# HGRN-2 intra-chunk score block: zero-padded keys on GpSimd and a single masked copy per head

A Trainium2 kernel in Tile, reviewed for correctness before it was run.

## The reference

~~~python
import jax, jax.numpy as jnp
from jax import lax
import numpy as np
D_MODEL = 1024
BATCH = 1
SEQ = 512
DEPTH = 2
N_MIXERS = 2
N_ATT_LAYERS = (DEPTH + 1) // 2
N_HGRN_LAYERS = DEPTH // 2
FOX_HEADS = 16
FOX_HEAD_DIM = D_MODEL // FOX_HEADS
FOX_Q_BLOCK = 128
HGRN_EXPAND = 128
HGRN_HEADS = D_MODEL // HGRN_EXPAND
HGRN_DK = HGRN_EXPAND
HGRN_DV = D_MODEL // HGRN_HEADS
HGRN_CHUNK = 64
FFN_DIM = 2816
CONV_WIDTH = 3
RMS_EPS = 1e-6
kernel_name = "fox_hgrn2_convffn_hybrid"
def rmsnorm(x, g):
    x32 = x.astype(jnp.float32)
    y = x32 * lax.rsqrt(jnp.mean(x32 * x32, axis=-1, keepdims=True) + RMS_EPS)
    return (y * g.astype(jnp.float32)).astype(x.dtype)
def fox_mixer(h, w_in, b_f, w_out):
    B, S, D = h.shape
    H, hd, QB = FOX_HEADS, FOX_HEAD_DIM, FOX_Q_BLOCK
    nqb = S // QB
    proj = h @ w_in
    q, k, v, fl = jnp.split(proj, [D, 2 * D, 3 * D], axis=-1)
    logf = jax.nn.log_sigmoid((fl + b_f).astype(jnp.float32))
    c = jnp.cumsum(logf, axis=1).transpose(0, 2, 1)
    qb = q.reshape(B, nqb, QB, H, hd).transpose(1, 0, 3, 2, 4)
    k = k.reshape(B, S, H, hd).transpose(0, 2, 1, 3)
    v = v.reshape(B, S, H, hd).transpose(0, 2, 1, 3)
    cqb = c.reshape(B, H, nqb, QB).transpose(2, 0, 1, 3)
    starts = jnp.arange(nqb, dtype=jnp.int32) * QB
    s_pos = jnp.arange(S, dtype=jnp.int32)
    scale = 1.0 / np.sqrt(hd)
    def block(args):
        qi, cqi, st = args
        logits = jnp.einsum('bhqd,bhkd->bhqk', qi, k).astype(jnp.float32) * scale
        logits = logits + (cqi[..., :, None] - c[:, :, None, :])
        t_pos = st + jnp.arange(QB, dtype=jnp.int32)
        logits = jnp.where(s_pos[None, :] <= t_pos[:, None], logits, -jnp.inf)
        p = jax.nn.softmax(logits, axis=-1)
        return jnp.einsum('bhqk,bhkd->bhqd', p.astype(v.dtype), v)
    o = lax.map(block, (qb, cqb, starts))
    o = o.transpose(1, 0, 3, 2, 4).reshape(B, S, D)
    return o @ w_out
def hgrn2_mixer(h, w_in, lb, onorm_g, w_out):
    B, S, D = h.shape
    H, Dk, Dv, C = HGRN_HEADS, HGRN_DK, HGRN_DV, HGRN_CHUNK
    nc = S // C
    proj = h @ w_in
    q, fl, i, g = jnp.split(proj, 4, axis=-1)
    q = jax.nn.silu(q).astype(jnp.float32)
    f = lb + (1.0 - lb) * jax.nn.sigmoid(fl.astype(jnp.float32))
    k = 1.0 - f
    logf = jnp.log(f)
    def to_chunks(t, d):
        return t.reshape(B, nc, C, H, d).transpose(0, 3, 1, 2, 4)
    q, k, logf = to_chunks(q, Dk), to_chunks(k, Dk), to_chunks(logf, Dk)
    iv = to_chunks(i.astype(jnp.float32), Dv)
    b = jnp.cumsum(logf, axis=3)
    b_last = b[..., -1:, :]
    q_dec = q * jnp.exp(b)
    k_inv = k * jnp.exp(-b)
    k_state = k * jnp.exp(b_last - b)
    A = jnp.einsum('bhncd,bhnsd->bhncs', q_dec, k_inv)
    causal = jnp.tril(jnp.ones((C, C), dtype=bool))
    A = jnp.where(causal, A, 0.0)
    o_intra = jnp.einsum('bhncs,bhnsv->bhncv', A, iv)
    U = jnp.einsum('bhnsd,bhnsv->bhndv', k_state, iv)
    decay = jnp.exp(b_last[..., 0, :])
    def step(state, xs):
        dec, u = xs
        return dec[..., None] * state + u, state
    s0 = jnp.zeros((B, H, Dk, Dv), jnp.float32)
    _, s_prev = lax.scan(step, s0, (jnp.moveaxis(decay, 2, 0), jnp.moveaxis(U, 2, 0)))
    s_prev = jnp.moveaxis(s_prev, 0, 2)
    o = o_intra + jnp.einsum('bhncd,bhndv->bhncv', q_dec, s_prev)
    o = o.transpose(0, 2, 3, 1, 4).reshape(B, S, H, Dv)
    o = o * lax.rsqrt(jnp.mean(o * o, axis=-1, keepdims=True) + RMS_EPS)
    o = o * onorm_g.astype(jnp.float32).reshape(H, Dv)
    o = o.reshape(B, S, D).astype(h.dtype) * jax.nn.silu(g)
    return o @ w_out
def conv_ffn(h, w_up, conv_w, conv_b, w_down):
    S = h.shape[1]
    u = h @ w_up
    up = jnp.pad(u, ((0, 0), (CONV_WIDTH - 1, 0), (0, 0)))
    y = conv_b
    for j in range(CONV_WIDTH):
        y = y + conv_w[j] * up[:, j:j + S]
    gate, val = jnp.split(y, 2, axis=-1)
    return (jax.nn.silu(gate) * val) @ w_down
def setup_inputs(seed: int = 0) -> dict:
    key = jax.random.key(seed)
    ks = jax.random.split(key, 16)
    D, F = D_MODEL, FFN_DIM
    nrm = lambda k, shape, s: jax.random.normal(k, shape, jnp.float32) * s
    return {
        "x": nrm(ks[0], (BATCH, SEQ, D), 1.0),
        "att_norm_g": 1.0 + nrm(ks[1], (N_ATT_LAYERS, D), 0.02),
        "att_w_in": nrm(ks[2], (N_ATT_LAYERS, D, 3 * D + FOX_HEADS), D ** -0.5),
        "att_b_f": 3.0 + nrm(ks[3], (N_ATT_LAYERS, FOX_HEADS), 0.5),
        "att_w_out": nrm(ks[4], (N_ATT_LAYERS, D, D), D ** -0.5),
        "hgrn_norm_g": 1.0 + nrm(ks[5], (N_HGRN_LAYERS, D), 0.02),
        "hgrn_w_in": nrm(ks[6], (N_HGRN_LAYERS, D, 4 * D), D ** -0.5),
        "hgrn_lb_logits": nrm(ks[7], (DEPTH, D), 0.1),
        "hgrn_onorm_g": 1.0 + nrm(ks[8], (N_HGRN_LAYERS, D), 0.02),
        "hgrn_w_out": nrm(ks[9], (N_HGRN_LAYERS, D, D), D ** -0.5),
        "ffn_norm_g": 1.0 + nrm(ks[10], (DEPTH, D), 0.02),
        "ffn_w_up": nrm(ks[11], (DEPTH, D, 2 * F), D ** -0.5),
        "ffn_conv_w": nrm(ks[12], (DEPTH, CONV_WIDTH, 2 * F), CONV_WIDTH ** -0.5),
        "ffn_conv_b": nrm(ks[13], (DEPTH, 2 * F), 0.02),
        "ffn_w_down": nrm(ks[14], (DEPTH, F, D), F ** -0.5),
        "final_norm_g": 1.0 + nrm(ks[15], (D,), 0.02),
    }
def reference(x, att_norm_g, att_w_in, att_b_f, att_w_out, hgrn_norm_g, hgrn_w_in,
              hgrn_lb_logits, hgrn_onorm_g, hgrn_w_out, ffn_norm_g, ffn_w_up,
              ffn_conv_w, ffn_conv_b, ffn_w_down, final_norm_g):
    sm = jax.nn.softmax(hgrn_lb_logits.astype(jnp.float32), axis=0)
    lower_bounds = jnp.cumsum(sm, axis=0) - sm[0:1]
    for layer in range(DEPTH):
        j = layer // N_MIXERS
        if layer % N_MIXERS == 0:
            x = x + fox_mixer(rmsnorm(x, att_norm_g[j]), att_w_in[j], att_b_f[j], att_w_out[j])
        else:
            x = x + hgrn2_mixer(rmsnorm(x, hgrn_norm_g[j]), hgrn_w_in[j],
                                lower_bounds[layer], hgrn_onorm_g[j], hgrn_w_out[j])
        x = x + conv_ffn(rmsnorm(x, ffn_norm_g[layer]), ffn_w_up[layer], ffn_conv_w[layer],
                         ffn_conv_b[layer], ffn_w_down[layer])
    return rmsnorm(x, final_norm_g)
_first_inputs = setup_inputs
def setup_inputs(seed=0):
    import zlib
    import numpy as np
    out = dict(_first_inputs(seed))
    spreads = {}
    factors = {}
    for name, (base, spread) in spreads.items():
        noise = np.random.default_rng([zlib.crc32(name.encode()), seed]).standard_normal(out[name].shape)
        drawn = base * np.exp(spread * noise) if base else spread * noise
        out[name] = __import__('jax').numpy.asarray(drawn.astype(out[name].dtype))
    for name, factor in factors.items():
        out[name] = (out[name] * factor).astype(out[name].dtype)
    return out
_narrow_inputs = setup_inputs
def setup_inputs(seed=0):
    out = dict(_narrow_inputs(seed))
    wider = {'att_norm_g': 4.7,
     'hgrn_norm_g': 4.32,
     'hgrn_lb_logits': 9.69,
     'hgrn_onorm_g': 7.0,
     'ffn_norm_g': 3.04,
     'final_norm_g': 3.22}
    for name, times in wider.items():
        mean = out[name].mean()
        out[name] = (mean + times * (out[name] - mean)).astype(out[name].dtype)
    return out
_drawn_inputs = setup_inputs
def setup_inputs(seed=0):
    import zlib
    import numpy as np
    out = dict(_drawn_inputs(seed))
    spreads = {}
    factors = {}
    for name, (base, spread) in spreads.items():
        noise = np.random.default_rng([zlib.crc32(name.encode()), seed]).standard_normal(out[name].shape)
        drawn = base * np.exp(spread * noise) if base else spread * noise
        out[name] = __import__('jax').numpy.asarray(drawn.astype(out[name].dtype))
    for name, factor in factors.items():
        out[name] = (out[name] * factor).astype(out[name].dtype)
    return out
~~~

## The kernel before

This version passed the check below.

~~~python
from contextlib import ExitStack
import concourse.bass as bass
import concourse.tile as tile
from concourse import mybir
from concourse.masks import make_identity
from concourse._compat import with_exitstack
F32 = mybir.dt.float32
F32R = mybir.dt.float32r
U32 = mybir.dt.uint32
AF = mybir.ActivationFunctionType
ALU = mybir.AluOpType
AX = mybir.AxisListType
PSUM = bass.MemoryType.PSUM
P = 128
D = 1024
S = 512
NB = D // P
NT = S // P
HEADS = 16
HD = 64
FFN = 2816
NF = FFN // P
HH = 8
EPS = 1e-6
BIG = -1.0e30
G_ATT, G_HGRN, G_FFN, G_FIN, G_ON, G_LB = 0, 1, 2, 4, 5, 6
OFF = (0, 512, 1024, 896)
@with_exitstack
def trunk(ctx, tc, xT, gains, convs, bf, wqkv, wf, wo, wup, wdn, wh, wi, who, out):
    nc = tc.nc
    V, A, PE, G = nc.vector, nc.scalar, nc.tensor, nc.gpsimd
    cpool = ctx.enter_context(tc.tile_pool(name="cpool", bufs=1))
    wpool = ctx.enter_context(tc.tile_pool(name="wpool", bufs=4))
    xgpool = ctx.enter_context(tc.tile_pool(name="xgpool", bufs=1))
    ps = ctx.enter_context(tc.tile_pool(name="ps", bufs=3, space=PSUM))
    def bank(name):
        return ps.tile([P, S], F32, tag="b", name=name)
    def side(name):
        return ps.tile([P, S], F32, tag="s", name=name)
    def lbank(name):
        return ps.tile([P, S], F32, tag="lg", name=name, bufs=2)
    gn = cpool.tile([P, 8, NB], F32, name="gn")
    ident = cpool.tile([P, P], F32, name="ident")
    make_identity(nc, ident)
    ones = cpool.tile([P, P], F32, name="ones")
    G.memset(ones, 1.0)
    epst = cpool.tile([P, 1], F32, name="epst")
    G.memset(epst, EPS)
    def split(dst_h, dst_l, src):
        A.copy(dst_h, src)
        V.tensor_tensor(dst_l, src, dst_h.bitcast(F32), op=ALU.subtract)
    def chunk(ap, n, name):
        raw = wpool.tile([P, 1024], F32, tag="raw", name=f"raw_{name}", bufs=2)
        nc.sync.dma_start(raw[:, :n], ap)
        h = wpool.tile([P, 1024], F32R, tag="wh", name=f"wh_{name}")
        l = wpool.tile([P, 1024], F32R, tag="wl", name=f"wl_{name}")
        split(h[:, :n], l[:, :n], raw[:, :n])
        return h, l
    def flat(ap):
        return ap.rearrange("p a b -> p (a b)")
    def mm3(o, wh_, wl_, xh_, xl_, first, last):
        PE.matmul(o, wh_, xh_, start=first, stop=False)
        PE.matmul(o, wh_, xl_, start=False, stop=False)
        PE.matmul(o, wl_, xh_, start=False, stop=last)
    def proj(ap, xh, xl, name, kb=NB, bank=bank):
        o = bank(f"pj_{name}")
        for k0 in range(0, kb, 8):
            n = min(8, kb - k0)
            h, l = chunk(flat(ap[:, k0:k0 + n, :]), n * P, f"{name}_{k0}")
            for k in range(n):
                kk = k0 + k
                c = slice(k * P, (k + 1) * P)
                mm3(o, h[:, c], l[:, c], xh[kk], xl[kk], kk == 0, kk == kb - 1)
                yield
        return o
    def early(aps, xh, xl, name, *more):
        os_, ws = [], []
        def block(i, k):
            while xl[k] is None:
                yield
            (h, l), c = ws[i][k // 4], slice(k % 4 * P, (k % 4 + 1) * P)
            mm3(os_[i], h[:, c], l[:, c], xh[k], xl[k], k == 0, k == NB - 1)
            yield
        for i in range(3 + len(more)):
            if i < 3:
                os_.append(bank(f"pj_{name}{i}"))
                w = chunk(flat(aps[i]), 1024, f"{name}{i}")
                ws.append([[t[:, :512] for t in w], [t[:, 512:] for t in w]])
            else:
                bk, free = more[i - 3]
                while not free():
                    yield
                os_.append(bk(f"pj_{name}{i}"))
                raw = wpool.tile([P, 1024], F32, tag="raw", name=f"raw_{name}{i}", bufs=2)
                nc.sync.dma_start(raw, flat(aps[i]))
                w = [[xgpool.tile([P, S], F32R, tag=f"{t}{2 * i - 2 + j}", name=f"w{t}_{name}{i}{j}")
                      for t in ("xh", "xl")] for j in range(2)]
                for j in range(2):
                    split(*w[j], raw[:, j * 512:(j + 1) * 512])
                ws.append(w)
            for k in range(NB - 2):
                yield from block(i, k)
        for k in range(NB - 2, NB):
            for i in range(len(ws)):
                yield from block(i, k)
        return os_
    def finish(gen):
        while True:
            try:
                next(gen)
            except StopIteration as e:
                return e.value
    def conduct(main, *sides):
        value, t, alive = None, 0, True
        todo = [[0, g] for g in sides]
        while alive or todo:
            if alive:
                try:
                    next(main)
                except StopIteration as e:
                    value, alive = e.value, False
            t += 1
            for x in list(todo):
                while True:
                    due = x[0]
                    if not (due() if callable(due) else due <= t):
                        break
                    try:
                        r = next(x[1])
                    except StopIteration:
                        todo.remove(x)
                        break
                    x[0] = r if callable(r) else t + r
        return value
    def lnexp():
        tc.keep_in_program_order(A.preload_act_table_set("natural_log_exp_and_others"))
    class Norm:
        def __init__(self, gi, name):
            self.gi, self.name = gi, name
            self.xh, self.xl, self.acc = [None] * NB, [None] * NB, None
        def block(self, j, xj, sq=True):
            nm = f"{self.name}{j}"
            self.xh[j] = xgpool.tile([P, S], F32R, tag=f"xh{j}", name=f"xh_{nm}")
            self.xl[j] = xgpool.tile([P, S], F32R, tag=f"xl{j}", name=f"xl_{nm}")
            g = gn[:, self.gi, j:j + 1]
            A.activation(self.xh[j], xj, AF.Copy, scale=g)
            V.scalar_tensor_tensor(self.xl[j], xj, g, self.xh[j].bitcast(F32), op0=ALU.mult, op1=ALU.subtract)
            if sq:
                self.square(j, xj)
        def square(self, j, xj):
            nm = f"{self.name}{j}"
            if self.acc is None:
                self.acc = xgpool.tile([P, S], F32, tag="nacc", name=f"nacc_{self.name}", bufs=1)
                A.activation(self.acc, xj, AF.Square)
            else:
                sq = xgpool.tile([P, S], F32, tag="nsq", name=f"nsq_{nm}", bufs=2)
                A.activation(sq, xj, AF.Square)
                V.tensor_add(self.acc, self.acc, sq)
        def finish(self, load=True):
            t = side(f"nss_{self.name}")
            if load is None:
                PE.matmul(t, ones, self.acc, start=True, stop=True)
            else:
                h = xgpool.tile([P, S], F32R, tag="nsq", name=f"nsh_{self.name}", bufs=2)
                l = xgpool.tile([P, S], F32R, tag="nsq", name=f"nsl_{self.name}", bufs=2)
                split(h, l, self.acc)
                PE.matmul(t, onesr, h, start=True, stop=False)
                PE.matmul(t, onesr, l, start=False, stop=True)
            r = xgpool.tile([P, S], F32, tag="rstd", name=f"rstd_{self.name}", bufs=1)
            rsqrt(r, t, 1.0 / D, self.name, load)
            return r
    def rsqrt(r, ssq, scale, name, load=True):
        shp = list(r.shape)
        tag = "nsq" if shp[-1] == S else "rsc"
        y = xgpool.tile(shp, F32, tag=tag, name=f"rsy_{name}", bufs=2)
        if load:
            lnexp()
        A.activation(y, ssq, AF.Ln, scale=scale, bias=epst)
        A.activation(y, y, AF.Exp, scale=-0.5)
        a = xgpool.tile(shp, F32, tag=tag, name=f"rsa_{name}", bufs=2)
        V.tensor_scalar(a, ssq, scale, EPS, op0=ALU.mult, op1=ALU.add)
        V.tensor_mul(r, y, y)
        V.scalar_tensor_tensor(r, a, -0.5, r, op0=ALU.mult, op1=ALU.mult)
        V.scalar_tensor_tensor(r, r, 1.5, y, op0=ALU.add, op1=ALU.mult)
    oscope = ExitStack()
    opool = oscope.enter_context(tc.tile_pool(name="opool", bufs=1, side="right"))
    with tc.tile_pool(name="att", bufs=2, side="right") as ap_:
        def tmp(name, rows=P):
            return ap_.tile([rows, S], F32, tag="tmp", name=name, bufs=3)
        A.preload_act_table_set("natural_log_exp_and_others")
        norm = Norm(G_ATT, "a")
        xin = [opool.tile([P, S], F32, name=f"xin{j}", bufs=1, tag=f"oh{j}") for j in range(NB)]
        wst = [opool.tile([P, S], F32, name=f"wst{j}", bufs=1, tag=f"ol{j}") for j in range(6)]
        wqk = [[wpool.tile([P, 1024], F32R, tag=t, name=f"{t}_qk{w}") for t in ("wh", "wl")] for w in range(2)]
        pieces = ((0, 1), (1, 4), (4, 8))
        nc.sync.dma_start(gn, gains)
        nc.sync.dma_start(xin[0], xT[:, 0])
        for i, (a, b) in enumerate(pieces):
            for w in range(2):
                nc.sync.dma_start(wst[2 * i + w][:, :(b - a) * P], flat(wqkv[w * 8][:, a:b, :]))
            for j in range(max(a, 1), b):
                nc.sync.dma_start(xin[j], xT[:, j])
        oq, ok = bank("pj_q0"), bank("pj_k0")
        for j in range(NB):
            for i, (a, b) in enumerate(pieces):
                if j == a:
                    for w in range(2):
                        c = slice(a * P, b * P)
                        split(wqk[w][0][:, c], wqk[w][1][:, c], wst[2 * i + w][:, :(b - a) * P])
            norm.block(j, xin[j], sq=False)
            c = slice(j * P, (j + 1) * P)
            for o, (h, l) in zip((oq, ok), wqk):
                mm3(o, h[:, c], l[:, c], norm.xh[j], norm.xl[j], j == 0, j == NB - 1)
        xh, xl = norm.xh, norm.xl
        for j in range(NB):
            norm.square(j, xin[j])
        rstd = norm.finish(load=None)
        fraw = opool.tile([P, NB, HEADS], F32, name="fraw", bufs=1, tag="ol6")
        nc.sync.dma_start(fraw, wf)
        fwh = opool.tile([P, NB, HEADS], F32R, name="fwh", bufs=1, tag="ol7")
        fwl = ap_.tile([P, NB, HEADS], F32R, tag="tmp", name="fwl", bufs=3)
        ov = finish(proj(wqkv[16], xh, xl, "v0", bank=lbank))
        split(fwh, fwl, fraw)
        of = side("pj_wf")
        for k in range(NB):
            mm3(of[:HEADS], fwh[:, k], fwl[:, k], xh[k], xl[k], k == 0, k == NB - 1)
        cv = cpool.tile([P, 2, 2 * NF, 4], F32, name="cv")
        nc.gpsimd.dma_start(cv, convs)
        bft = cpool.tile([HEADS, 1], F32, name="bft")
        nc.gpsimd.dma_start(bft, bf)
        identr = cpool.tile([P, P], F32R, name="identr")
        V.tensor_copy(identr, ident)
        onesr = cpool.tile([P, P], F32R, name="onesr")
        V.tensor_copy(onesr, ones)
        st = []
        for i in range(4):
            t = {n: ap_.tile([P, S], F32R, name=f"{n}{i}", bufs=1) for n in ("KX", "QX", "KK", "QQ")}
            for n in ("KX", "QX"):
                G.memset(t[n][64:68].bitcast(F32), 1.0)
            st.append(t)
        maskw = ap_.tile([P, S], F32, name="maskw", bufs=1)
        G.memset(maskw, 0.0)
        G.affine_select(out=maskw[:, 384:512], in_=maskw[:, 384:512], pattern=[[-1, 128]],
                        compare_op=ALU.is_ge, fill=BIG, base=0, channel_multiplier=1)
        vst = []
        for i in range(2):
            vh = ap_.tile([P, NT, 192], F32R, name=f"vh{i}", bufs=1)
            vl = ap_.tile([P, NT, 192], F32R, name=f"vl{i}", bufs=1)
            G.memset(vh[:, :, 64:128].bitcast(F32), 1.0)
            G.memset(vl[:, :, 64:128].bitcast(F32), 0.0)
            vst.append((vh, vl))
        cc = ap_.tile([32 + HEADS, S], F32R, name="cc", bufs=1)
        ch, cl = cc[:HEADS], cc[32:]
        def forget():
            z, e = tmp("fz", HEADS), tmp("fe", HEADS)
            V.tensor_mul(z, of[:HEADS], rstd[:HEADS])
            V.tensor_scalar(z, z, bft, None, op0=ALU.add)
            V.scalar_tensor_tensor(e, z, -1.0, z, op0=ALU.mult, op1=ALU.max)
            A.activation(e, e, AF.Exp, scale=-1.0)
            A.activation(e, e, AF.Ln, bias=1.0)
            V.scalar_tensor_tensor(z, z, 0.0, e, op0=ALU.min, op1=ALU.subtract)
            m8 = tmp("m8", HEADS)
            G.memset(m8, 1.0)
            V.tensor_tensor_scan(e, m8, z, initial=0.0, op0=ALU.mult, op1=ALU.add)
            V.tensor_scalar(ch, e, -8.0, None, op0=ALU.mult)
            V.scalar_tensor_tensor(cl, e, -8.0, ch.bitcast(F32), op0=ALU.mult, op1=ALU.subtract)
        done = {"k": 0, "v": 0, "max": 0, "logits": 0, "out": 0}
        def qk(w, hp, o):
            nm = "qk"[w]
            t32 = tmp(f"{nm}32_{hp}")
            V.tensor_mul(t32, o, rstd)
            th = ap_.tile([P, S], F32R, tag="pth", name=f"{nm}h_{hp}", bufs=1)
            tl = ap_.tile([P, S], F32R, tag="ptl", name=f"{nm}l_{hp}", bufs=1)
            split(th, tl, t32)
            th, tl = th.bitcast(F32), tl.bitcast(F32)
            for e in range(2):
                r = slice(64 * e, 64 * e + 64)
                t = {n: a.bitcast(F32) for n, a in st[2 * (hp % 2) + e].items()}
                if w == 0:
                    nc.sync.dma_start(t["QX"][0:64], th[r])
                    nc.sync.dma_start(t["QQ"][0:64], tl[r])
                    nc.sync.dma_start(t["QQ"][64:128], th[r])
                else:
                    h = 2 * hp + e
                    nc.sync.dma_start(t["KX"][64:66], cc[h:h + 33:32].bitcast(F32))
                    nc.sync.dma_start(t["KX"][0:64], th[r])
                    nc.sync.dma_start(t["KK"][0:64], th[r])
                    nc.sync.dma_start(t["KK"][64:128], tl[r])
            done["k"] += w
        def values(hp, o):
            v32 = tmp(f"v32_{hp}")
            V.tensor_mul(v32, o, rstd)
            vh, vl = vst[hp % 2]
            tp = side(f"vT_{hp}")
            for i in range(NT):
                PE.transpose(tp[:, i * P:(i + 1) * P], v32[:, i * P:(i + 1) * P], ident)
            tpv = tp.rearrange("p (i e d) -> p i e d", e=2, d=64)
            vhv = vh.rearrange("p i (e d) -> p i e d", d=64)[:, :, 0::2, :]
            vlv = vl.rearrange("p i (e d) -> p i e d", d=64)[:, :, 0::2, :]
            A.copy(vhv, tpv)
            V.tensor_tensor(vlv, tpv, vhv.bitcast(F32), op=ALU.subtract)
            done["v"] += 1
        oh, ol = [None] * 8, [None] * 8
        queue = []
        def projections():
            for hp in range(8):
                for w, n in ((2, hp), (0, hp + 1), (1, hp + 1)):
                    if n == 8 or (hp == 0 and w == 2):
                        continue
                    while len(queue) == 3:
                        yield
                    bk = lbank if (hp, w) == (0, 0) else bank
                    o = yield from proj(wqkv[w * 8 + n], xh, xl, f"{'qkv'[w]}{n}", bank=bk)
                    queue.append((w, n, o))
            while queue:
                yield
            return (yield from early(wo, oh, ol, "wo", (side, lambda: done["max"] == 8),
                                         (lbank, lambda: done["logits"] == 8)))
        def operands():
            qk(0, 0, oq)
            forget()
            qk(1, 0, ok)
            values(0, ov)
            for hp in range(8):
                for w, n in ((2, hp), (0, hp + 1), (1, hp + 1)):
                    if n == 8 or (hp == 0 and w == 2):
                        continue
                    yield lambda: queue and done["out"] >= n - 1
                    w_, n_, o = queue.pop(0)
                    if w == 2:
                        values(n, o)
                    else:
                        qk(w, n, o)
        def maxima():
            for hp in range(8):
                yield lambda: done["k"] > hp
                yield 4
                tt = [st[2 * (hp % 2)], st[2 * (hp % 2) + 1]]
                mx = ap_.tile([P, NT, 2], F32, tag="mx", name=f"mx_{hp}")
                for e in range(2):
                    t = tt[e]
                    for i in range(NT):
                        n = P * (i + 1)
                        lp = side(f"mxp_{hp}_{e}_{i}")
                        PE.matmul(lp[:, :n], t["QX"][0:66, i * P:(i + 1) * P], t["KX"][0:66, :n],
                                  start=True, stop=True)
                        V.tensor_tensor_reduce(out=lp[:, :n], in0=lp[:, :n], in1=maskw[:, 512 - n:512], scale=1.0,
                                               scalar=-3.0e38, op0=ALU.add, op1=ALU.max,
                                               accum_out=mx[:, i, e:e + 1])
                        yield 0
                rr = ap_.tile([P, NT, 4], F32R, tag="rr", name=f"rr_{hp}")
                V.tensor_scalar(rr[:, :, 0::2], mx, -1.0, None, op0=ALU.mult)
                V.scalar_tensor_tensor(rr[:, :, 1::2], mx, -1.0, rr[:, :, 0::2].bitcast(F32),
                                       op0=ALU.mult, op1=ALU.subtract)
                yield 2
                rp = side(f"rp_{hp}")
                for i in range(NT):
                    PE.matmul(rp[0:4, i * P:(i + 1) * P], rr[:, i], identr, start=True, stop=True)
                rrow = ap_.tile([4, S], F32R, tag="rrow", name=f"rrow_{hp}", bufs=1)
                V.tensor_copy(rrow, rp[0:4])
                for e in range(2):
                    nc.sync.dma_start(tt[e]["QX"][66:68].bitcast(F32), rrow[2 * e:2 * e + 2].bitcast(F32))
                done["max"] += 1
        def attend():
            for hp in range(8):
                yield lambda: done["max"] > hp and done["v"] > hp
                yield 5
                tt = [st[2 * (hp % 2)], st[2 * (hp % 2) + 1]]
                vh, vl = vst[hp % 2]
                parts = {}
                def logits(key, *blocks):
                    nm = f"{hp}_{key}"
                    lg = lbank(f"lg_{nm}")
                    w = 0
                    for e, j, c in blocks:
                        n = S - P * j
                        reg = lg[:, c:c + n]
                        js = slice(j * P, (j + 1) * P)
                        t = tt[e]
                        PE.matmul(reg, t["KK"][:, js], t["QQ"][:, j * P:], start=True, stop=False)
                        PE.matmul(reg, t["KX"][0:68, js], t["QX"][0:68, j * P:], start=False, stop=True)
                    pt = ap_.tile([P, S], F32, tag="pt", name=f"pt_{nm}", bufs=2)
                    A.activation(pt, lg, AF.Exp, scale=0.125)
                    for e, j, c in blocks:
                        G.affine_select(out=pt[:, c:c + P], in_=pt[:, c:c + P], pattern=[[1, P]],
                                        compare_op=ALU.is_ge, fill=0.0, base=0, channel_multiplier=-1)
                    ph = ap_.tile([P, S], F32R, tag="ph", name=f"ph_{nm}", bufs=3)
                    pl = ap_.tile([P, S], F32R, tag="pl", name=f"pl_{nm}", bufs=3)
                    split(ph, pl, pt)
                    for e, j, c in blocks:
                        parts[e, j] = ph, pl, c
                def weigh(o, e, js):
                    cs = slice(64 * e, 64 * e + P)
                    for j in js:
                        ph, pl, c = parts[e, j]
                        s_ = slice(c, c + S - P * j)
                        oo = o[:, j * P:]
                        PE.matmul(oo, vh[:, j, cs], ph[:, s_], start=j == 0, stop=False)
                        PE.matmul(oo, vl[:, j, cs], ph[:, s_], start=False, stop=False)
                        PE.matmul(oo, vh[:, j, cs], pl[:, s_], start=False, stop=j == 2)
                dn = ap_.tile([P, S], F32, tag="dn", name=f"dn_{hp}", bufs=1)
                o32 = ap_.tile([P, S], F32, tag="o32", name=f"o32_{hp}", bufs=1)
                def evacuate(o, e):
                    a, b = slice(64 * e, 64 * e + 64), slice(64 - 64 * e, 128 - 64 * e)
                    A.copy(dn[a], o[b])
                    A.copy(o32[a], o[a])
                logits("a0", (0, 0, 0))
                yield 3
                logits("a1", (0, 1, 0), (0, 3, 384))
                yield 3
                logits("c", (0, 2, 0), (1, 2, 256))
                yield 3
                oa = side(f"pv_{hp}_0")
                weigh(oa, 0, (0,))
                logits("b0", (1, 0, 0))
                yield 2
                weigh(oa, 0, (1, 3))
                logits("b1", (1, 1, 0), (1, 3, 384))
                done["logits"] += 1
                yield 3
                weigh(oa, 0, (2,))
                evacuate(oa, 0)
                ob = side(f"pv_{hp}_1")
                weigh(ob, 1, (0,))
                yield 2
                weigh(ob, 1, (1, 3, 2))
                evacuate(ob, 1)
                rc = tmp(f"rc_{hp}")
                A.activation(rc, dn, AF.Ln)
                A.activation(rc, rc, AF.Exp, scale=-1.0)
                V.tensor_mul(dn, dn, rc)
                V.scalar_tensor_tensor(rc, dn, 2.0, rc, op0=ALU.subtract, op1=ALU.mult, reverse0=True)
                V.tensor_mul(o32, o32, rc)
                oh[hp] = opool.tile([P, S], F32R, tag=f"oh{hp}", name=f"oh{hp}", bufs=1)
                ol[hp] = opool.tile([P, S], F32R, tag=f"ol{hp}", name=f"ol{hp}", bufs=1)
                split(oh[hp], ol[hp], o32)
                done["out"] += 1
        begun = conduct(projections(), operands(), maxima(), attend())
    xpool = ctx.enter_context(tc.tile_pool(name="xpool", bufs=1))
    norm = Norm(G_FFN, "f0")
    xr = []
    for d in range(NB):
        x = xpool.tile([P, S], F32, name=f"x{d}", bufs=1)
        nc.sync.dma_start(x, xT[:, d])
        xr.append(x)
    for d in range(NB):
        o = begun[d] if d < len(begun) else finish(proj(wo[d], oh, ol, f"wo{d}"))
        V.tensor_add(xr[d], o, xr[d])
        norm.block(d, xr[d])
    oscope.close()
    def ffn(layer, norm, down):
        xh, xl = norm.xh, norm.xl
        with tc.tile_pool(name=f"ffn{layer}", bufs=2, side="right") as fp:
            us = []
            for i in range(4):
                u = fp.tile([P, S + 2], F32, name=f"us{i}", bufs=1)
                G.memset(u[:, 0:2], 0.0)
                us.append(u)
            gh, gl = [], []
            rstd = None
            for f in range(NF):
                ys = []
                for w in range(2):
                    c = w * NF + f
                    o = finish(proj(wup[layer, c], xh, xl, f"up{layer}_{c}"))
                    if rstd is None:
                        rstd = norm.finish(load=layer == 1)
                    u = us[(2 * f + w) % 4]
                    V.tensor_mul(u[:, 2:], o, rstd)
                    k = lambda i: cv[:, layer, c, i:i + 1]
                    y = fp.tile([P, S], F32, tag="y", name=f"y{layer}_{c}", bufs=3)
                    A.activation(y, u[:, 2:], AF.Identity, scale=k(2), bias=k(3))
                    V.scalar_tensor_tensor(y, u[:, 1:S + 1], k(1), y, op0=ALU.mult, op1=ALU.add)
                    V.scalar_tensor_tensor(y, u[:, 0:S], k(0), y, op0=ALU.mult, op1=ALU.add)
                    ys.append(y)
                A.activation(ys[0], ys[0], AF.Silu)
                V.tensor_mul(ys[0], ys[0], ys[1])
                a = fp.tile([P, S], F32R, name=f"gh{f}", bufs=1)
                b = fp.tile([P, S], F32R, name=f"gl{f}", bufs=1)
                split(a, b, ys[0])
                gh.append(a)
                gl.append(b)
            down(gh, gl)
    nh = Norm(G_HGRN, "h")
    def down0(gh, gl):
        for d in range(NB):
            o = finish(proj(wdn[0, d], gh, gl, f"dn0_{d}", kb=NF))
            V.tensor_add(xr[d], o, xr[d])
            nh.block(d, xr[d])
    ffn(0, norm, down0)
    with tc.tile_pool(name="hg", bufs=2, side="right") as hp_:
        xh, xl = nh.xh, nh.xl
        def tmp(name):
            return hp_.tile([P, S], F32, tag="tmp", name=name, bufs=8)
        lb = hp_.tile([P, NB], F32, name="lb", bufs=1)
        oml = hp_.tile([P, NB], F32, name="oml", bufs=1)
        e0 = hp_.tile([P, NB], F32, name="e0", bufs=1)
        e1 = hp_.tile([P, NB], F32, name="e1", bufs=1)
        l0, l1 = gn[:, G_LB], gn[:, G_LB + 1]
        V.tensor_tensor(lb, l0, l1, op=ALU.max)
        V.tensor_sub(e0, l0, lb)
        V.tensor_sub(e1, l1, lb)
        A.activation(e0, e0, AF.Exp)
        A.activation(e1, e1, AF.Exp)
        V.tensor_add(lb, e0, e1)
        V.reciprocal(lb, lb)
        V.tensor_mul(e0, e0, lb)
        V.tensor_mul(e1, e1, lb)
        V.tensor_add(lb, e0, e1)
        V.tensor_sub(lb, lb, e0)
        V.tensor_scalar(oml, lb, -1.0, 1.0, op0=ALU.mult, op1=ALU.add)
        rst = hp_.tile([P, S], F32, name="rst", bufs=1)
        G.memset(rst, 1.0)
        G.memset(rst[:, 0::P], 0.0)
        cm = hp_.tile([P, NT, P], F32, name="cm", bufs=1)
        G.memset(cm, 1.0)
        for i in range(NT):
            G.affine_select(out=cm[:, i], in_=cm[:, i], pattern=[[1, P]], compare_op=ALU.is_ge, fill=0.0,
                            base=0, channel_multiplier=-1)
        ats = []
        for i in range(2):
            t = hp_.tile([P, S], F32, name=f"at{i}", bufs=1)
            G.memset(t, 0.0)
            ats.append(t)
        rcol = hp_.tile([P, NT], F32, name="rcol", bufs=1)
        yh, yl = [None] * HH, [None] * HH
        iv = [None] * 4
        kq = {}
        done = {"core": 0, "out": 0}
        def project_i(c):
            os_ = [bank(f"i{c}_{i}") for i in range(2)]
            for kc in range(2):
                h, l = chunk(flat(wi[c][:, 4 * kc:4 * kc + 4]), 1024, f"wi{c}_{kc}")
                for k in range(4):
                    kk = 4 * kc + k
                    hs, ls = h[:, k * 256:(k + 1) * 256], l[:, k * 256:(k + 1) * 256]
                    for i in range(NT):
                        ts_ = slice(i * P, (i + 1) * P)
                        o = os_[i // 2][:, (i % 2) * 256:(i % 2 + 1) * 256]
                        PE.matmul(o, xh[kk][:, ts_], hs, start=kk == 0 and i % 2 == 0, stop=False,
                                  skip_group_check=True)
                        PE.matmul(o, xh[kk][:, ts_], ls, start=False, stop=False, skip_group_check=True)
                        PE.matmul(o, xl[kk][:, ts_], hs, start=False, stop=kk == NB - 1, skip_group_check=True)
                        if i % 2:
                            yield
            iv[c] = hp_.tile([P, NT, 256], F32, tag="iv", name=f"iv{c}", bufs=2)
            for i in range(NT):
                A.activation(iv[c][:, i], os_[i // 2][:, (i % 2) * 256:(i % 2 + 1) * 256], AF.Copy,
                             scale=rcol[:, i:i + 1])
        def main_hg():
            rstd = None
            for h in range(HH):
                o = yield from proj(wh[8 + h], xh, xl, f"hf{h}")
                if rstd is None:
                    rstd = nh.finish()
                    cp = side("cp")
                    for i in range(NT):
                        PE.matmul(cp[:, 2 * i:2 * i + 2], nh.acc[:, i * P:(i + 1) * P], ones[:, 0:2],
                                  start=True, stop=True)
                    rsqrt(rcol, cp[:, 0:2 * NT:2], 1.0 / D, "col", load=False)
                f = tmp(f"f{h}")
                V.tensor_mul(f, o, rstd)
                A.activation(f, f, AF.Sigmoid)
                V.tensor_scalar(f, f, oml[:, h:h + 1], lb[:, h:h + 1], op0=ALU.mult, op1=ALU.add)
                lf = tmp(f"lf{h}")
                lnexp()
                A.activation(lf, f, AF.Ln)
                V.tensor_scalar(f, f, -1.0, 1.0, op0=ALU.mult, op1=ALU.add)
                b = tmp(f"b{h}")
                V.tensor_tensor_scan(b, rst, lf, initial=0.0, op0=ALU.mult, op1=ALU.add)
                b = b.rearrange("p (a b) -> p a b", b=P)
                s3 = hp_.tile([P, 3, NT], F32, tag="s3", name=f"s3_{h}")
                V.tensor_copy(s3[:, 0], b[:, :, P - 1])
                V.tensor_copy(s3[:, 1], b[:, :, HD - 1])
                V.tensor_sub(s3[:, 2], s3[:, 0], s3[:, 1])
                V.tensor_tensor(b, b, s3[:, 1].unsqueeze(2).broadcast_to([P, NT, P]), op=ALU.subtract)
                A.activation(s3, s3, AF.Exp)
                A.activation(lf, flat(b), AF.Exp, scale=-1.0)
                while done["core"] < h - 1:
                    yield
                k_ = hp_.tile([P, S], F32, tag="k", name=f"k{h}")
                V.tensor_mul(k_, f, lf)
                A.activation(flat(b), flat(b), AF.Exp)
                o = yield from proj(wh[h], xh, xl, f"hq{h}")
                q = hp_.tile([P, S], F32, tag="q", name=f"q{h}")
                V.tensor_mul(q, o, rstd)
                sg = tmp(f"sq{h}")
                A.activation(sg, q, AF.Sigmoid)
                V.tensor_mul(q, q, sg)
                V.tensor_mul(q, q, flat(b))
                o = yield from proj(wh[16 + h], xh, xl, f"hg{h}")
                while done["out"] < h - 1:
                    yield
                g_ = hp_.tile([P, S], F32, tag="g", name=f"g{h}")
                V.tensor_mul(g_, o, rstd)
                sg = tmp(f"sg{h}")
                A.activation(sg, g_, AF.Sigmoid)
                V.tensor_mul(g_, g_, sg)
                if h % 2 == 0:
                    yield from project_i(h // 2)
                kq[h] = k_, q, g_, s3
            return (yield from early(who, yh, yl, "who"))
        def core():
            for h in range(HH):
                yield lambda: h in kq
                k_, q, g_, s3 = kq[h]
                i_ = lambda i: iv[h // 2][:, i, (h % 2) * P:(h % 2 + 1) * P]
                yield 1
                kp = lbank(f"kT{h}")
                for i in range(NT - 1):
                    t_ = slice(i * P, (i + 1) * P)
                    PE.transpose(kp[:, t_], k_[:, t_], ident)
                kt = hp_.tile([P, 3 * P], F32, tag="kt", name=f"kt{h}")
                A.copy(kt, kp[:, :3 * P])
                yield 2
                ap2 = lbank(f"A{h}")
                for i in range(NT):
                    t_, a_, b_ = (slice(i * P + a, i * P + b) for a, b in ((0, P), (0, HD), (HD, P)))
                    PE.matmul(ap2[:, b_], k_[:, t_], q[:, b_], start=True, stop=True)
                    PE.matmul(ap2[0:HD, a_], k_[:, a_], q[:, a_], start=True, stop=True)
                at = ats[h % 2]
                apv = ap2.rearrange("p (a b) -> p a b", b=P)
                atv = at.rearrange("p (a b) -> p a b", b=P)
                V.copy_predicated(atv[:, :, HD:], cm[:, :, HD:].bitcast(U32), apv[:, :, HD:])
                V.copy_predicated(atv[0:HD, :, 0:HD], cm[0:HD, :, 0:HD].bitcast(U32), apv[0:HD, :, 0:HD])
                up = side(f"U{h}")
                for i in range(NT - 1):
                    t_ = slice(i * P, (i + 1) * P)
                    PE.matmul(up[:, t_], kt[:, t_], i_(i), start=True, stop=True)
                sc = lambda a, i: s3[:, a, i:i + 1]
                sp = None
                sms = []
                for i in range(NT - 1):
                    t_ = slice(i * P, (i + 1) * P)
                    s_ = hp_.tile([P, P], F32, tag="S", name=f"S{h}_{i}")
                    V.tensor_scalar(s_, up[:, t_], sc(2, i), None, op0=ALU.mult)
                    if sp is not None:
                        V.scalar_tensor_tensor(s_, sp, sc(0, i), s_, op0=ALU.mult, op1=ALU.add)
                    m_ = hp_.tile([P, P], F32, tag="Sm", name=f"Sm{h}_{i}", bufs=6)
                    A.activation(m_, s_, AF.Copy, scale=sc(1, i + 1))
                    sms.append(m_)
                    sp = s_
                yield 5
                op = side(f"o{h}")
                for i in range(NT):
                    t_ = slice(i * P, (i + 1) * P)
                    PE.matmul(op[:, t_], at[:, t_], i_(i), start=True, stop=i == 0)
                    if i:
                        PE.matmul(op[:, t_], q[:, t_], sms[i - 1], start=False, stop=True)
                kq[h] = kq[h] + (op,)
                done["core"] += 1
        def outputs():
            for h in range(HH):
                yield lambda: done["core"] > h
                g_, op = kq[h][2], kq[h][4]
                sq = tmp(f"osq{h}")
                A.activation(sq, op, AF.Square)
                ss = hp_.tile([P, NT], F32, tag="oss", name=f"oss{h}")
                V.tensor_reduce(ss, sq.rearrange("p (a b) -> p a b", b=P), axis=AX.X, op=ALU.add)
                ro = hp_.tile([P, NT], F32, tag="oro", name=f"oro{h}")
                rsqrt(ro, ss, 1.0 / P, f"o{h}")
                on = tmp(f"on{h}")
                on = on.rearrange("p (a b) -> p a b", b=P)
                V.tensor_tensor(on, op.rearrange("p (a b) -> p a b", b=P),
                                ro.unsqueeze(2).broadcast_to([P, NT, P]), op=ALU.mult)
                yield 9
                tp = side(f"oT{h}")
                for i in range(NT):
                    PE.transpose(tp[:, i * P:(i + 1) * P], on[:, i], ident)
                V.scalar_tensor_tensor(g_, tp, gn[:, G_ON, h:h + 1], g_, op0=ALU.mult, op1=ALU.mult)
                yh[h] = hp_.tile([P, S], F32R, name=f"yh{h}", bufs=1)
                yl[h] = hp_.tile([P, S], F32R, name=f"yl{h}", bufs=1)
                split(yh[h], yl[h], g_)
                done["out"] += 1
        begun = conduct(main_hg(), core(), outputs())
        norm = Norm(G_FFN + 1, "f1")
        for d in range(NB):
            o = begun[d] if d < len(begun) else finish(proj(who[d], yh, yl, f"who{d}"))
            V.tensor_add(xr[d], o, xr[d])
            norm.block(d, xr[d])
    nf = Norm(G_FIN, "fin")
    def down1(gh, gl):
        H = S // 2
        for d in range(NB - 1):
            o = finish(proj(wdn[1, d], gh, gl, f"dn1_{d}", kb=NF))
            V.tensor_add(xr[d], o, xr[d])
            nf.square(d, xr[d])
            A.activation(xr[d], xr[d], AF.Copy, scale=gn[:, G_FIN, d:d + 1])
        d = NB - 1
        ws = []
        for k0 in range(0, NF, 4):
            n = min(4, NF - k0)
            if k0 % 8 == 0:
                raw = wpool.tile([P, 1024], F32, tag="raw", name=f"raw_dnl{k0}", bufs=2)
                m = min(8, NF - k0)
                nc.sync.dma_start(raw[:, :m * P], flat(wdn[1, d][:, k0:k0 + m, :]))
            h = xgpool.tile([P, S], F32R, tag=f"xh{k0 // 4}", name=f"wh_dnl{k0}")
            l = xgpool.tile([P, S], F32R, tag=f"xl{k0 // 4}", name=f"wl_dnl{k0}")
            a = (k0 % 8) * P
            split(h[:, :n * P], l[:, :n * P], raw[:, a:a + n * P])
            ws.append((h, l))
        lnexp()
        for i in range(2):
            t = slice(i * H, (i + 1) * H)
            o = bank(f"pj_dnl{i}")[:, :H]
            for k in range(NF):
                h, l = ws[k // 4]
                c = slice((k % 4) * P, (k % 4 + 1) * P)
                mm3(o, h[:, c], l[:, c], gh[k][:, t], gl[k][:, t], k == 0, k == NF - 1)
            x = xr[d][:, t]
            V.tensor_add(x, o, x)
            sq = xgpool.tile([P, H], F32, tag="fsq", name=f"fsq{i}", bufs=2)
            A.activation(sq, x, AF.Square)
            A.activation(x, x, AF.Copy, scale=gn[:, G_FIN, d:d + 1])
            s = side(f"fss{i}")[:, :H]
            PE.matmul(s, ones, nf.acc[:, t], start=True, stop=False)
            PE.matmul(s, ones, sq, start=False, stop=True)
            r = xgpool.tile([P, H], F32, tag="frs", name=f"frs{i}", bufs=2)
            rsqrt(r, s, 1.0 / D, f"fin{i}", load=False)
            for q, tag in enumerate(("xl7", "xh6", "xh7", "xl6")):
                y = xgpool.tile([P, 2, H], F32, tag=tag, name=f"y{i}{q}")
                for j in range(2):
                    (G if q == 0 else V).tensor_mul(y[:, j], xr[2 * q + j][:, t], r)
                    if q == 1:
                        nc.sync.dma_start(out[2 + j][:, t], y[:, j])
                if q != 1:
                    (nc.sync if q else nc.scalar).dma_start(out[2 * q:2 * q + 2, :, t].rearrange("b p t -> p b t"), y)
    ffn(1, norm, down1)
def kernel(x, att_norm_g, att_w_in, att_b_f, att_w_out, hgrn_norm_g, hgrn_w_in, hgrn_lb_logits,
           hgrn_onorm_g, hgrn_w_out, ffn_norm_g, ffn_w_up, ffn_conv_w, ffn_conv_b, ffn_w_down, final_norm_g):
    import numpy as np
    import concourse.bacc as bacc
    from concourse.bass_utils import run_bass_kernel_spmd
    def arr(a):
        return np.asarray(a)
    def cols(w):
        k, n = w.shape
        return w.reshape(k // P, P, n // P, P).transpose(2, 1, 0, 3)
    def vec(v):
        return v.reshape(-1, P).T
    w_in, w_h = arr(att_w_in)[0], arr(hgrn_w_in)[0]
    lbl, fg = arr(hgrn_lb_logits), arr(ffn_norm_g)
    cw, cb = arr(ffn_conv_w), arr(ffn_conv_b)
    ins = {
        "xT": arr(x)[0].T.reshape(NB, P, S).transpose(1, 0, 2),
        "gains": np.stack([vec(v) for v in (arr(att_norm_g)[0], arr(hgrn_norm_g)[0], fg[0], fg[1],
                                            arr(final_norm_g), arr(hgrn_onorm_g)[0], lbl[0], lbl[1])], axis=1),
        "convs": np.concatenate([cw, cb[:, None]], axis=1).reshape(2, 4, 2 * NF, P).transpose(3, 0, 2, 1),
        "bf": arr(att_b_f)[0][:, None],
        "wqkv": cols(w_in[:, :3 * D]),
        "wf": w_in[:, 3 * D:].reshape(NB, P, HEADS).transpose(1, 0, 2),
        "wo": cols(arr(att_w_out)[0]),
        "wup": np.stack([cols(w) for w in arr(ffn_w_up)]),
        "wdn": np.stack([cols(w) for w in arr(ffn_w_down)]),
        "wh": cols(np.concatenate([w_h[:, :2 * D], w_h[:, 3 * D:]], axis=1)),
        "wi": w_h[:, 2 * D:3 * D].reshape(NB, P, 4, 256).transpose(2, 1, 0, 3),
        "who": cols(arr(hgrn_w_out)[0]),
    }
    nc = bacc.Bacc("TRN2", target_bir_lowering=False, num_devices=1)
    arrays, args = {}, []
    for name, a in ins.items():
        a = np.ascontiguousarray(a)
        arrays[f"in_{name}"] = a
        args.append(nc.dram_tensor(f"in_{name}", a.shape, mybir.dt.from_np(a.dtype), kind="ExternalInput").ap())
    args.append(nc.dram_tensor("out_y", (NB, P, S), F32, kind="ExternalOutput").ap())
    with tile.TileContext(nc) as tc:
        trunk(tc, *args)
    r = run_bass_kernel_spmd(nc, [arrays], core_ids=[0])
    y = r.results[0]["out_y"]
    return np.ascontiguousarray(y.reshape(D, S).T)[None]
~~~

## The change

Each 128-token chunk's score block was built from a full-height matmul for the right 64 columns and a 64-row matmul for the left 64, followed by two predicated copies. The change keeps two persistent tiles `kz0` and `kz1` that hold the first-half keys of each chunk and zeros in the second half. The left matmul then fills all 128 rows, with finite zeros where the causal mask rejects everything. One `V.copy_predicated` over the whole bank replaces two, and GpSimd, otherwise nearly idle here, does the small key copy.

~~~diff
--- before.py
+++ after.py
@@ -521,8 +521,13 @@
         for i in range(2):
             t = hp_.tile([P, S], F32, name=f"at{i}", bufs=1)
             G.memset(t, 0.0)
             ats.append(t)
+        kzs = []
+        for i in range(2):
+            t = hp_.tile([P, S], F32, name=f"kz{i}", bufs=1)
+            G.memset(t, 0.0)
+            kzs.append(t)
         rcol = hp_.tile([P, NT], F32, name="rcol", bufs=1)
         yh, yl = [None] * HH, [None] * HH
         iv = [None] * 4
         kq = {}
@@ -603,8 +608,11 @@
         def core():
             for h in range(HH):
                 yield lambda: h in kq
                 k_, q, g_, s3 = kq[h]
+                kz = kzs[h % 2]
+                G.tensor_copy(kz.rearrange("p (a b) -> p a b", b=P)[:, :, 0:HD],
+                              k_.rearrange("p (a b) -> p a b", b=P)[:, :, 0:HD])
                 i_ = lambda i: iv[h // 2][:, i, (h % 2) * P:(h % 2 + 1) * P]
                 yield 1
                 kp = lbank(f"kT{h}")
                 for i in range(NT - 1):
@@ -616,14 +624,12 @@
                 ap2 = lbank(f"A{h}")
                 for i in range(NT):
                     t_, a_, b_ = (slice(i * P + a, i * P + b) for a, b in ((0, P), (0, HD), (HD, P)))
                     PE.matmul(ap2[:, b_], k_[:, t_], q[:, b_], start=True, stop=True)
-                    PE.matmul(ap2[0:HD, a_], k_[:, a_], q[:, a_], start=True, stop=True)
+                    PE.matmul(ap2[:, a_], kz[:, t_], q[:, a_], start=True, stop=True)
                 at = ats[h % 2]
-                apv = ap2.rearrange("p (a b) -> p a b", b=P)
-                atv = at.rearrange("p (a b) -> p a b", b=P)
-                V.copy_predicated(atv[:, :, HD:], cm[:, :, HD:].bitcast(U32), apv[:, :, HD:])
-                V.copy_predicated(atv[0:HD, :, 0:HD], cm[0:HD, :, 0:HD].bitcast(U32), apv[0:HD, :, 0:HD])
+                V.copy_predicated(at.rearrange("p (a b) -> p a b", b=P), cm.bitcast(U32),
+                                  ap2.rearrange("p (a b) -> p a b", b=P))
                 up = side(f"U{h}")
                 for i in range(NT - 1):
                     t_ = slice(i * P, (i + 1) * P)
                     PE.matmul(up[:, t_], kt[:, t_], i_(i), start=True, stop=True)
~~~

## The check

The check is the build for the chip, then a run in the instruction-level simulator with its race detector on. The run must end, and the outputs must be finite and agree with the reference within bounds. The ways it can end:

A. it passes
B. a data race: two accesses to the same memory (SBUF, PSUM or DRAM) that nothing orders, a PSUM bank conflict among them
C. a semaphore race: a wait that different increments can meet, or an increment or clear that is not ordered with a wait and can change what the wait sees
D. deadlock or hang: instructions wait on each other for ever, whether the build finds the cycle, the simulator stops, or the run times out
E. NaN or inf turns up in an output or on the way
F. wrong values: finite, but they differ from the reference by more than the check allows
G. a read of memory that was never written or still holds another tile's data, or an access out of bounds
H. the build refuses the kernel: no space, an operand or instruction that the hardware rules do not allow, or a check of the builder such as low-precision accumulation
I. the chip stops the program with an error

## The review, before the run

**Overflow block and mask (first risk).** Keys are scaled by exp(-(b - b_mid)) and queries by exp(b - b_mid), so late keys against early queries could be huge. The old code never computed that block. The new code multiplies zeros by `q[:, a_]`. That gives 0 unless `q` is inf or NaN, and the passing version already fed the same `q[:, a_]` to unmasked rows.

For rows 0..63 the stationary columns `kz[:, t_]` equal `k_[:, a_]`, so the values are unchanged. Rows 64..127 come out 0. `cm` keeps c - s >= 0, so in columns 0..63 rows 64..127 are never selected and `at` keeps its memset zero. The masked triangle of the right half is computed as before.

**Uninitialised reads.** The full-bank predicated copy now reads `ap2[64:128, a_]`, which the old matmul left unwritten. `PE.matmul(ap2[:, a_], kz[:, t_], ...)` writes all 128 rows. Four chunks times two 64-column pieces cover all 512 columns. `kz` is fully written: `G.memset(t, 0.0)` over 512 columns, then the copy into columns 0..63 of each chunk. No later write touches the second halves, so reuse at h+2 still finds zeros there.

**PSUM written-bits.** Every matmul into `ap2` has `start=True, stop=True` on disjoint columns. A later start clears bits in the bank but not data, and nothing accumulates. The previous version used the same pattern.

**Ordering.** `k_` is written once by `V.tensor_mul(k_, f, lf)`, then read by GpSimd and PE. GpSimd writes `kz` and PE reads it. The copy for h+2 must follow PE's reads at h on the same tile. All of these are ordinary tile accesses inside the context, so the framework derives the semaphores. Memset and copy act on the same partitions, so each Q7 core follows only its own writes. No hand-written semaphore exists.

**Slots and deadlock.** `kz0` and `kz1` have distinct names and `bufs=1`, the same form as `at0` and `at1`. No rotating tag gains an allocation. `k_` has two slots and gains one reader, traced before the core's own PE reads. `while done["core"] < h - 1` still ensures that head h-2's readers are traced before slot reuse. The GpSimd copy waits for `k_` of this head and, on `kz`, for its memset and PE work of head h-2, all traced earlier, so no cycle forms. GpSimd's other HGRN work is setup memsets and selects.

**SBUF space (the place deserving least trust).** The addition is 2 x 2048 = 4096 B per partition.
- Left side: cpool about 3.8 KB, wpool 40,960, xgpool about 47,104 and xpool 16,384, together about 108.2 KB.
- The Trainium skill's "SBUF — State Buffer" page gives about 208 KiB usable (212,992 B), leaving about 104.7 KB.
- The `hg` pool was about 85.4 KB: 32,768 for `yh`/`yl`, 16,384 for `tmp`, 12,288 for k/q/g, 8,192 for `iv`, and the rest small. It is now about 89.5 KB.
- The `ffn` pool on the same side already needs about 104.5 KB (88 KiB of `gh`/`gl`, four `us`, three `y`) and builds. The new total lies below a footprint already accepted.

PSUM is unchanged at 3 + 3 + 2 = 8 banks.

**Shapes and dtypes.** The GpSimd copy is [128,4,64] F32 to F32, SBUF only, so the engine's lack of PSUM access does not matter. The matmul is K=128, M=128, N=64, all F32. The predicated copy has [128,4,128] for output, mask and data. `cm.bitcast(U32)` on a 3-D tile has precedent in `split(fwh, fwl, fraw)`, which bitcasts a 3-D tile. Every operand starts at partition 0, so no quadrant hazard arises.

**Generators.** The inserted statement lies between two existing yields and changes no counter.

Chances: A 94%, B 1%, C 0.3%, D 1%, E 0.7%, F 1%, G 0.7%, H 1%, I 0.3%.

Forecast: A.

## The result

The version passed the check. It also gave the right result on a Trainium2 chip.

## An earlier try

An earlier version of this change produced NaN or inf:

~~~text
NonfiniteError: A0_5555 has 350 nonfinite elements, 0.5340576171875%
~~~

From that version to this one:

~~~diff
--- before.py
+++ after.py
@@ -522,6 +522,11 @@
             t = hp_.tile([P, S], F32, name=f"at{i}", bufs=1)
             G.memset(t, 0.0)
             ats.append(t)
+        kzs = []
+        for i in range(2):
+            t = hp_.tile([P, S], F32, name=f"kz{i}", bufs=1)
+            G.memset(t, 0.0)
+            kzs.append(t)
         rcol = hp_.tile([P, NT], F32, name="rcol", bufs=1)
         yh, yl = [None] * HH, [None] * HH
         iv = [None] * 4
@@ -604,6 +609,9 @@
             for h in range(HH):
                 yield lambda: h in kq
                 k_, q, g_, s3 = kq[h]
+                kz = kzs[h % 2]
+                G.tensor_copy(kz.rearrange("p (a b) -> p a b", b=P)[:, :, 0:HD],
+                              k_.rearrange("p (a b) -> p a b", b=P)[:, :, 0:HD])
                 i_ = lambda i: iv[h // 2][:, i, (h % 2) * P:(h % 2 + 1) * P]
                 yield 1
                 kp = lbank(f"kT{h}")
@@ -615,8 +623,9 @@
                 yield 2
                 ap2 = lbank(f"A{h}")
                 for i in range(NT):
-                    t_ = slice(i * P, (i + 1) * P)
-                    PE.matmul(ap2[:, t_], k_[:, t_], q[:, t_], start=True, stop=True)
+                    t_, a_, b_ = (slice(i * P + a, i * P + b) for a, b in ((0, P), (0, HD), (HD, P)))
+                    PE.matmul(ap2[:, b_], k_[:, t_], q[:, b_], start=True, stop=True)
+                    PE.matmul(ap2[:, a_], kz[:, t_], q[:, a_], start=True, stop=True)
                 at = ats[h % 2]
                 V.copy_predicated(at.rearrange("p (a b) -> p a b", b=P), cm.bitcast(U32),
                                   ap2.rearrange("p (a b) -> p a b", b=P))
~~~

## Which parts matter

Each of these was run through the same check:

- the change without its part at lines 620 to 625 (from `PE.matmul(ap2[0:HD, a_], k_[:, a_], q[:, a_], start=True, stop=True)`) of the kernel before: passed the check

## Why

**The block that must not be computed.** In each 128-token chunk, keys carry exp(-(b_s - b_mid)) and queries carry exp(b_c - b_mid), where b_mid is taken at index `HD - 1`. A score therefore carries exp(b_c - b_s), and b does not rise within a chunk, since f is at most 1.

- Early key with early query, and late key with late query: the positive exponent covers at most 63 steps of decay.
- Early key with late query: the exponent is never positive.
- Late key with early query: it covers up to 127 positive steps, although each factor alone covers only about 64.

In the last block both exponents can be large and positive at once, so its product can overflow while both of its factors stay finite.

**What the earlier try decides.** That version issued `PE.matmul(ap2[:, t_], k_[:, t_], q[:, t_], start=True, stop=True)` and used the same full mask. It stopped with `A0_5555 has 350 nonfinite elements, 0.5340576171875%`. The ratio 350 / 65,536 is exactly that percentage, and 65,536 is 128 x 512, the size of the bank `lbank(f"A{h}")`. The name fits head 0.

The mask would have rejected these positions, but the check reports values on the way, so masking afterwards was too late. The other three blocks hold the same products in the versions that pass. The 350 elements must therefore lie in rows 64..127 and columns 0..63 of the chunks.

**What replaces it.** `PE.matmul(ap2[:, a_], kz[:, t_], q[:, a_], start=True, stop=True)` takes rows 0..63 from the copied early keys and rows 64..127 from zeros. Zero times a finite query is zero. The passing kernel before already multiplied `q[:, a_]` with real keys into unmasked scores, so those queries are finite. Copying 128 columns instead of `0:HD` would restore the overflow (not run).

**Written everywhere that is read.** The single `V.copy_predicated` now covers the whole bank, including rows 64..127 of the left columns, which the old matmul never wrote. The new matmul writes all 128 rows, and four chunks of two 64-column pieces cover 512 columns. Keeping the old half-height matmul with the full copy would read PSUM that this tile had not written (not run). `G.memset(t, 0.0)` fills `kz` before any copy, and no later write touches the second halves, so they are still zero when the tile is used again.

**Reuse of `kz`.** `kz = kzs[h % 2]` gives a tile back after two heads. `core()` runs heads in order, so the copy for head h+2 is traced after head h's four left-half matmuls. Both are ordinary tile accesses, so the dependency tracking makes GpSimd wait for those reads and PE wait for the copy. `k_` gains one reader, traced before `done["core"] += 1`, and the producer's `while done["core"] < h - 1` still precedes the slot's next use.

**Result outside the mask.** Rows 64..127 of the left columns stay at the memset zero of `ats`, because `cm` is zero there. The selected scores are the same products as before.

**The run with a part left out.** Reverting lines 620 to 625 restores the old matmul and both masked copies, with `kz` still allocated and filled but unread. It passed. The two tiles and the GpSimd copy are therefore harmless alone, and the old arithmetic was also sound.

**Not settled.** That run reverts the matmul and the masked copy together, so neither was tested alone. No run shows how close the remaining blocks come to overflow on other inputs.

## On a chip

The version was also run on a Trainium2 chip and gave the right result, so correctness on these inputs is not left open. The Trainium skill's page "PSUM — Partial Sum Buffer" says that a matmul with the first flag clears written-bits but not data, and here every matmul into the bank starts its own group on disjoint columns. Speed on the chip is not shown.

## The review in hindsight

The forecast was right. The deciding step was naming late keys against early queries as the block the old code "never computed", and then showing that rows 64..127 "come out 0" because `q[:, a_]` was already finite in unmasked scores. The second half of the argument, that the new matmul writes the rows which the full-bank copy newly reads, was also closed by counting columns.

One weakness is real. The review said the block "could be huge" without comparing the exponents: up to 127 steps there against at most 63 elsewhere. It gave its least trust to SBUF space, which its own sum had already bounded by the `ffn` pool that builds. The earlier try shows that the zero half of `kz` is the place the change depends on.

## What to carry to other kernels

When a masked block is computed in order to simplify the code, check that its values are finite before the mask. The earlier try here failed on the intermediate bank although the mask would have dropped those elements. For a product of two rescaled factors, add the exponents of both over the whole block, since each factor can be finite while the product is not. When one wide copy replaces several narrow ones, count that every element it reads has been written.
